# A change to a kernel

A Trainium2 kernel in Tile. Each change is traced through the code before it is run; then its result is given, and at the end why.

## The inputs

From the reference program:

~~~python
D_MODEL = 1024
BATCH = 1
SEQ = 512
DEPTH = 1
N_MEM = 256
GDN_HEADS = 8
GDN_DK = 128
GDN_DV = 128
GDN_KW = GDN_HEADS * GDN_DK
GDN_VW = GDN_HEADS * GDN_DV
SHORT_CONV = 4
CHUNK = 64
CONV_CH = D_MODEL
CONV_WIDTH = 31
XATTN_HEADS = 4
XATTN_HD = D_MODEL // XATTN_HEADS
D_FF = 2816
QKV_W = 2 * GDN_KW + GDN_VW
IN_SIZES = (QKV_W, GDN_VW, GDN_HEADS, GDN_HEADS, 2 * CONV_CH, 2 * D_MODEL)
IN_WIDTH = QKV_W + GDN_VW + 2 * GDN_HEADS + 2 * CONV_CH + 2 * D_MODEL
DN_ALPHA = (2 * DEPTH) ** 0.25
DN_BETA = (8 * DEPTH) ** -0.25
LN_EPS = 1e-5
RMS_EPS = 1e-6
_first_inputs = first_inputs
_narrow_inputs = first_inputs
HEAD_DIM = 64
RET_HEADS = 8
NSA_HEADS = 8
NSA_KV_HEADS = 2
NSA_GROUP = NSA_HEADS // NSA_KV_HEADS
D_RET = RET_HEADS * HEAD_DIM
D_NSA = NSA_HEADS * HEAD_DIM
D_MIX = D_RET + D_NSA
D_KV = NSA_KV_HEADS * HEAD_DIM
N_BRANCH = 3
RET_CHUNK = 128
ROPE_THETA = 10000.0
CMP_BLOCK = 32
CMP_STRIDE = 16
CMP_HIDDEN = 256
SLC_BLOCK = 64
SLC_TOPK = 16
EPS = 1e-6
def setup_inputs(seed=0):
    out = dict(first_inputs(seed))
    for name, value in second_inputs(seed + 1).items():
        if name != "x":
            out[name + "_2"] = value
    for name, value in third_inputs(seed + 2).items():
        if name != "x":
            out[name + "_3"] = value
    return out
def setup_inputs(seed=0):
    import zlib
    import numpy as np
    out = dict(_drawn_inputs(seed))
    spreads = {}
    factors = {'b_gate_3': 8.0}
    for name, (base, spread) in spreads.items():
        noise = np.random.default_rng([zlib.crc32(name.encode()), seed]).standard_normal(out[name].shape)
        drawn = base * np.exp(spread * noise) if base else spread * noise
        out[name] = __import__('jax').numpy.asarray(drawn.astype(out[name].dtype))
    for name, factor in factors.items():
        out[name] = (out[name] * factor).astype(out[name].dtype)
    return out
~~~

## The kernel

This version passes the check below. Parts that the changes do not touch are left out, as marked.

~~~python
# ... lines 1 to 6 stand in the diff
from concourse import mybir
from concourse._compat import with_exitstack
FT = mybir.dt.float32
FR = mybir.dt.float32r
AF = mybir.ActivationFunctionType
OP = mybir.AluOpType
AX = mybir.AxisListType
PSUM = bass.MemoryType.PSUM
DRAM = bass.MemoryType.DRAM
T = 512
D = 1024
FF = 2816
ALPHA = 2.0 ** 0.25
LN_EPS = 1e-5
# ... lines 21 to 28 stand in the diff
def shape_constants():
    f32 = np.float32
    p = np.arange(128)[:, None]
    j = np.arange(128)[None, :]
# ... lines 33 to 37 left out
    for i, b in enumerate((16, 32)):
        m[4 + i] = (p // (2 * b) == j // (2 * b)) & ((p // b) % 2 == 1) & ((j // b) % 2 == 0)
    m[6] = np.where(j <= p, 0.0, NEG)
    squares = np.ascontiguousarray(m.transpose(1, 0, 2))
# ... lines 42 to 44 left out
    decay = np.where(diff >= 0, np.exp(log_g[:, None, None] * np.maximum(diff, 0)), 0.0) * 0.125
    decay = decay.astype(f32)
# ... lines 47 to 71 left out
    return {
        "k_squares": squares, "k_decay": decay, "k_rope": np.ascontiguousarray(rope.astype(f32)),
# ... lines 74 to 76 left out
class Act:
    def __init__(self, make, per=2):
        self.make, self.per, self.tiles = make, per, {}
    def pair(self, i):
        if i not in self.tiles:
            self.tiles[i] = (self.make(), self.make())
        return self.tiles[i]
    def hi(self, k):
        return self.pair(k // self.per)[0][:, k % self.per]
    def lo(self, k):
        return self.pair(k // self.per)[1][:, k % self.per]
@with_exitstack
# ... lines 89 to 94 stand in the diff
        return f"{x}{n_names[0]}"
    cpool = ctx.enter_context(tc.tile_pool(name="cpool", bufs=1))
    ypool = ctx.enter_context(tc.tile_pool(name="ypool", bufs=6))
    dpool = ctx.enter_context(tc.tile_pool(name="dpool", bufs=1, space=DRAM))
    rpool = ctx.enter_context(tc.tile_pool(name="rpool", bufs=1))
    wpool = ctx.enter_context(tc.tile_pool(name="wpool", bufs=1, side="right"))
    xpool = ctx.enter_context(tc.tile_pool(name="xpool", bufs=4, side="right"))
    now = {"lo": V, "dq": S, ("sb", "wr"): (rpool, 2), ("sb", "wh"): (wpool, 4), ("sb", "wl"): (wpool, 4)}
    class room:
        def __init__(self, upper=(), **tags):
            self.sides = {"left": tags, "right": dict(upper)}
        def __enter__(self):
            self.stack = ExitStack()
            self.before = {t: now.get(("sb", t)) for tags in self.sides.values() for t in tags}
            for side, tags in self.sides.items():
                if tags:
                    pool = self.stack.enter_context(tc.tile_pool(name=nm("sb"), bufs=1, side=side, reuse_waits="tile"))
                    now.update({("sb", t): (pool, n) for t, n in tags.items()})
# ... lines 113 to 120 left out
        at = 0
# ... lines 122 to 125 left out
    def work(tag, shape, dt=FT):
        pool, n = now["sb", tag]
        return pool.tile(list(shape), dt, tag=tag, name=nm(tag), bufs=n)
    def slot(dt=FR, shape=(128, 2, T), tag="m"):
        return work(tag, shape, dt)
    def xslot():
        return xpool.tile([128, 4, T], FR, tag="x", name=nm("x"))
    def t2(shape=(128, T), dt=FT):
        return work("t2", shape, dt)
    def t1(shape=(128, 128), dt=FT):
        return ypool.tile(list(shape), dt, tag="t1", name=nm("t1"))
    def tiny(shape, tag="tiny"):
        return ypool.tile(list(shape), FT, tag=tag, name=nm(tag), bufs=24 if tag == "tiny" else 6)
    def bank(shape=(128, T), tag="pj"):
        turn = turns[tag]
        i = turn[0] + turn[2] % turn[1]
        turn[2] += 1
# ... lines 143 to 169 stand in the diff
                pass
    def seq(*gens):
        for g in gens:
            yield from g
    def interleave(*weighted):
        live = [[g, w, 0.0] for g, w in weighted]
        while live:
            it = min(live, key=lambda e: e[2] / e[1])
            before = pe_ns[0]
            try:
                next(it[0])
            except StopIteration:
                live.remove(it)
# ... lines 183 to 214 stand in the diff
    V.memset(nhalf, -0.5)
    cols = {}
    def columns(rows):
        r = t1()
        V.memset(r, 0.0)
        at = 0
        for key, src in rows:
            n, w = src.shape
            S.dma_start(r[at:at + n, :w], src)
            cols[key] = at
            at += n
        p = tbank((128, T))
        PE.transpose(p[:, :128], r, ident)
        c = cpool.tile([128, 128], FT, name=nm("cols"))
        A.copy(c, p[:, :128])
        for key, src in rows:
            cols[key] = c[:, cols[key]:cols[key] + src.shape[0]]
# ... lines 232 to 236 left out
        S.dma_start(t, bass.AP(tensor=ap.tensor, offset=ap.offset, ap=[[0, 128], [1, n]]))
# ... lines 238 to 241 left out
        S.dma_start(t, bass.AP(tensor=ap.tensor, offset=ap.offset, ap=[[0, 128], [1, D]]))
        return t
    def dram_w(name):
        ap = a[name]
        return ap.rearrange("o r c -> (o r) c") if len(ap.shape) == 3 else ap
    def split(src, hi, lo, eng=None):
        A.copy(hi, src)
        (eng or V).tensor_sub(lo, src, hi.bitcast(FT))
    def wload(src, k0, kn, c0, cn, eng=None):
        n = kn * cn
        raw, hi, lo = work("wr", (128, 1024)), work("wh", (128, 1024), FR), work("wl", (128, 1024), FR)
        rv, hv, lv = (t[:, :n].rearrange("p (k c) -> p k c", k=kn) for t in (raw, hi, lo))
        now["dq"].dma_start(rv, src[k0 * 128:(k0 + kn) * 128, c0:c0 + cn].rearrange("(k p) c -> p k c", p=128))
        split(raw[:, :n], hi[:, :n], lo[:, :n], eng or now["lo"])
        return hv, lv
# ... lines 257 to 264 left out
    def inv_sqrt(o, x, scale, eps, n):
        V.tensor_scalar(o, x, scale, eps, OP.mult, OP.add)
        G.tensor_tensor(o, o, nhalf[:, :n], OP.pow)
# ... lines 268 to 277 left out
    def feature_proj(src, c0, nf, act, nk, consume, tag="pj", group=2):
        f = 0
        while f < nf:
            n = min(group, nf - f)
            ps = [bank(tag=tag) for _ in range(n)]
            step = 8 // n if nk > 8 // n else nk
# ... lines 284 to 299 left out
        for src, c0, banks in jobs:
# ... lines 301 to 314 left out
    def token_proj(src, c0, cn, act, nk, consume, tail=0, start=0, fine=False):
        per = max(1, min(nk, 1024 // cn))
        chunks = [(k0, min(per, nk - k0)) for k0 in range(0, nk, per)]
        chunks = chunks[start // per:] + chunks[:start // per]
        last = (start or nk) - 1
        held = []
        ps = {} if tail >= len(chunks) else {tt: bank() for tt in range(4)}
# ... lines 322 to 344 left out
    x_dram, acts = {}, {}
    def residual(rows, tag="m"):
# ... lines 347 to 352 left out
    def block_out(act, nk, src, ys, alpha, norm, key, dest=None, tail=3, start=0, tag="m"):
# ... lines 354 to 356 left out
        acts[key] = new
        sts = []
        def first(tt, p):
            yh = ys[tt][:, :512]
            V.scalar_tensor_tensor(yh, yh, alpha, p, OP.mult, OP.add)
            if norm is not None:
                sts.append(tiny((128, 2, 6), "st"))
                V.bn_stats(sts[tt][:, 0], yh)
        def second(tt, p):
# ... lines 366 to 368 left out
            rows = None
            if dest is not None:
                rows = dest[tt * 128:(tt + 1) * 128]
            else:
                rows = dpool.tile([128, D], FT, name=nm("xd"))
                x_dram.setdefault(key, []).append(rows)
            plain = dest is None and key != "b1_4"
            def done(i):
# ... lines 377 to 396 left out
        yield from token_proj(src, 0, 512, act, nk, first, start=start)
        yield from token_proj(src, 512, 512, act, nk, second, tail=tail)
# ... lines 399 to 401 left out
        A.activation(z, y, AF.Square, accum_out=ss)
# ... lines 403 to 408 left out
    def swiglu(act, wg, gc, wu, uc, scale, h, f0, f1, first=None):
# ... lines 410 to 437 left out
    def ffn(act, wg, gc, wu, uc, wd, scale, res, norm, key, dest=None):
# ... lines 439 to 442 left out
        src = dram_w(wd)
        def part(c0):
            def consume(tt, p):
                y = ys[tt][:, c0:c0 + 512]
                V.scalar_tensor_tensor(y, y, ALPHA, p, OP.mult, OP.add)
            return consume
        for c0 in (0, 512):
# ... lines 450 to 465 left out
    def setup_columns():
# ... lines 467 to 471 left out
        taps = a["conv_dw_w"].rearrange("o j (c p) -> (o j c) p", p=128)
        for i in range(2):
            columns([(f"taps{i}", taps[i * 124:(i + 1) * 124])])
        q4 = a["gdn_conv_qkv"].rearrange("o j (c p) -> (o j c) p", p=128)
        columns([("q4", q4)])
        r = t2((128, 4, 2, 64))
        for i, n in enumerate(("q_norm_w_2", "k_norm_slc_2", "k_norm_win_2", "k_norm_cmp_2")):
            ap = a[n]
            S.dma_start(r[0:1, i], bass.AP(tensor=ap.tensor, offset=ap.offset, ap=[[64, 1], [0, 2], [1, 64]]))
        p = tbank((128, T))
        for i in range(4):
            PE.transpose(p[:, i:i + 1], r[0:1, i].rearrange("p a d -> p (a d)"), ident[0:1, 0:1])
        c = cpool.tile([128, 4], FT, name="c4")
        A.copy(c, p[:, :4])
        V.tensor_scalar(c[:, 0:1], c[:, 0:1], 0.125, None, OP.mult)
        for i, key in enumerate(("qn2", "ksn", "kwn", "kcn2")):
            cols[key] = c[:, i:i + 1]
        yield
    def tap31(j, c):
# ... lines 491 to 524 stand in the diff
            y = slot(FT, (128, D), "ma")
            st = tiny((128, 2, 6))
            ps = []
            for kk in range(2):
                p = tbank()
                for j in range(4):
                    c = 4 * kk + j
                    PE.transpose(p[:, j], cv["out"][c // 2][:, c % 2, tt * 128:(tt + 1) * 128], ident)
                A.copy(y[:, kk * 512:(kk + 1) * 512].rearrange("p (j d) -> p j d", j=4), p)
                V.bn_stats(st[:, kk], y[:, kk * 512:(kk + 1) * 512])
            mv = tiny((128, 2))
            V.bn_aggr(mv, st)
            r = tiny((128, 1))
            inv_sqrt(r, mv[:, 1:2], 1.0, LN_EPS, 1)
            V.tensor_scalar(y, y, mv[:, 0:1], r, OP.subtract, OP.mult)
            ys.append(y)
            yield
        cv["rows"] = ys
# ... lines 543 to 555 left out
    gd = {}
    def gdn_gates():
# ... lines 558 to 570 left out
        def sm(i):
# ... lines 572 to 600 left out
        gd["rows"] = dpool.tile([32, 128], FT, name="gcrow")
        S.dma_start(gd["rows"], row[:32])
        V.tensor_tensor(small[:, 3], pc[:, 32:64], small[:, 5], OP.subtract)
# ... lines 604 to 608 left out
        gd.update(rq=sm(6), beta=sm(0), ngc=sm(7), egc=sm(1), negc=sm(2), kd=sm(3), egl=sm(4))
        yield
    def four(x, h):
        return x[:, :, h:h + 1].to_broadcast([128, 4, 128])
    def gdn_start():
        ps = {i: bank() for i in (1, 0, 2)}
        gd["pre", 0] = ps
        yield from by_halves([(dram_w("w_in"), i * 1024, [ps[i]]) for i in (1, 0, 2)], acts["b1_1"])
# ... lines 617 to 630 stand in the diff
                turn(p[:, c], x[:, c], ident)
            return p
# ... lines 633 to 671 stand in the diff
                return cols["q4"][:, c:c + 1]
# ... lines 673 to 702 stand in the diff
            for c in range(2):
                ch = 2 * cc + c
                mm(p[:, c], kq[:, ch, 0], kq[:, ch])
            for c in range(2):
                ch = 2 * cc + c
# ... lines 708 to 751 stand in the diff
        def b4(m):
            return m[:, None, :].to_broadcast([128, 4, 128])
        for n in (16, 32, 64):
            pairs = [(slice(0, 128), slice(0, 128))]
            if n > 16:
                pairs = [(slice(i, i + n), slice(i + n, i + 2 * n)) for i in range(0, 128, 2 * n)]
                q = slice(0, pairs[-1][0].stop)
                p = bank(tag="gt", shape=(128, 4, 128))
# ... lines 760 to 766 stand in the diff
                    mm(p[r, c, q], mt[q, c, r], X[q, c, q])
            if n == 16:
                V.tensor_tensor(X, p, b4(lev[:, 0]), OP.mult)
# ... lines 770 to 776 stand in the diff
                    mm(p[q, c, r], X[r, c, q], Y[r, c, r])
            if n == 16:
                V.tensor_tensor(Y, Y, p, OP.subtract)
# ... lines 780 to 786 stand in the diff
            r = t1()
            if c:
                p = bank(tag="gt", shape=(128, 4, 128))
                mm(p[:, 0], kq[:, c, 0], Sx)
                mm(p[:, 1], kq[:, c, 1], Sx)
                V.scalar_tensor_tensor(r, p[:, 0], gd["negc"][:, c, h:h + 1], v[:, c], OP.mult, OP.add)
# ... lines 793 to 804 stand in the diff
            mm(p[:, 0], at[:, c], vn)
            if c < 3:
                Sn = t1()
                if c:
                    V.scalar_tensor_tensor(Sn, Sx, gd["egl"][:, c, h:h + 1], p[:, 1], OP.mult, OP.add)
                else:
                    A.copy(Sn, p[:, 1])
                Sx = Sn
            if c:
# ... lines 814 to 831 stand in the diff
            turn(p[:, c], o[:, c], ident)
        if h // 2 not in gd:
# ... lines 834 to 853 stand in the diff
        gd[key] = tiles
        def consume(f, p):
            if f % 2 == 0:
                tiles.append(slot(FT, tag=tag))
            b = 0.0 if bias is None else bias[:, f:f + 1]
            A.activation(tiles[f // 2][:, f % 2], p, AF.Sigmoid, bias=b)
        yield from feature_proj(w, c0, 8, act, 8, consume, bt, group)
# ... lines 861 to 867 left out
    def gated(key, w, act, nk, bias, tag="pj"):
        w = dram_w(w)
# ... lines 870 to 882 left out
        acts[ykey] = act
# ... lines 884 to 924 left out
        ps = [bank(tag=tag), bank(tag=tag)]
# ... lines 926 to 937 left out
    def soft(ps, P_, gate=None):
        m = tiny((128, 1))
        V.reduce_max(m, ps, axis=AX.X, negate=True)
        s_ = tiny((128, 1))
        A.activation(P_, ps, AF.Exp, bias=m, scale=1.0, accum_out=s_)
# ... lines 943 to 947 left out
    def cross_queries():
# ... lines 949 to 951 left out
        def consume(f, p):
            A.activation(qt.hi(f), p, AF.Copy, scale=1.0 / 16)
            V.scalar_tensor_tensor(qt.lo(f), p, 1.0 / 16, qt.hi(f).bitcast(FT), OP.mult, OP.subtract)
        ps = [bank() for _ in range(3)]
# ... lines 956 to 959 left out
    def cross_attention():
# ... lines 961 to 964 left out
        def unit(h, tt):
# ... lines 966 to 991 left out
        yield from staggered([unit(h, tt) for h in range(4) for tt in range(4)])
# ... lines 993 to 996 left out
        s_ = work(n2["sq"], (128, 8, 64))
# ... lines 998 to 1007 left out
        A.activation(hi, p, AF.Copy, scale=col)
        V.scalar_tensor_tensor(lo, p, col, hi.bitcast(FT), OP.mult, OP.subtract)
    def nsa_keys():
# ... lines 1011 to 1014 left out
        def consume(tt, p):
# ... lines 1016 to 1031 left out
    def nsa_queries():
# ... lines 1033 to 1036 left out
        def consume(tt, p):
            ts_ = slice(tt * 128, (tt + 1) * 128)
            pv = p.rearrange("p (h d) -> p h d", h=8)
            r = head_rms(pv, 8)
            q = work("o", (128, 8, 64))
            V.tensor_tensor(q, pv, r[:, :, None].to_broadcast([128, 8, 64]), OP.mult)
            pt = tbank()
            for j in range(4):
                PE.transpose(pt[:, j], q[:, 2 * j:2 * j + 2].rearrange("p u d -> p (u d)"), ident)
            qs = n2["q"].rearrange("p (j u) t -> p j u t", u=2)
            for u in range(2):
                ps, os_ = slice(u * 64, u * 64 + 64), slice(64 - u * 64, 128 - u * 64)
                A.activation(qs[ps, :, u, ts_], pt[ps], AF.Copy, scale=col[ps])
                V.scalar_tensor_tensor(qs[os_, :, u, ts_], pt[ps], col[ps], qs[ps, :, u, ts_].bitcast(FT),
                                       OP.mult, OP.subtract)
# ... lines 1052 to 1059 left out
        s_ = work(n2["sq"], (128, T))
# ... lines 1061 to 1071 left out
    def compress():
        w = dram_w("w_in_2")
        act = acts["b1_4"]
        for i, nmx in enumerate(("k", "v")):
# ... lines 1076 to 1084 left out
            def consume(f, p):
                for g in range(2):
                    for par in range(2):
                        ps_ = slice(par * 64, (par + 1) * 64)
                        src = p[g * 64:(g + 1) * 64, par:par + 1]
                        view = bass.AP(tensor=src.tensor, offset=src.offset,
                                       ap=[list(src.ap[0]), [2, 16], [16, 31]])
                        V.tensor_tensor(ff[ps_, :, g * 32:g * 32 + 31], view,
                                        pos[ps_, :, None].to_broadcast([64, 16, 31]), OP.add)
# ... lines 1094 to 1140 left out
    def nsa_attention():
# ... lines 1142 to 1261 left out
        units = []
# ... lines 1263 to 1268 left out
    def staggered(units):
        live, units = [], list(units)
# ... lines 1271 to 1280 left out
    def overlapped(units, depth):
        live = []
        units = list(units)
# ... lines 1284 to 1293 left out
    def ret_qk(key, c0):
# ... lines 1295 to 1297 left out
        def consume(tt, p):
# ... lines 1299 to 1312 left out
        yield from token_proj(w, c0, 512, act, 8, consume, tail=4, fine=True)
    def ret_v():
        w = dram_w("w_in_2")
        n2["rv"] = [slot(FT, tag="r") for _ in range(2)]
        def consume(tt, p):
            A.copy(n2["rv"][tt // 2][:, tt % 2], p)
        yield from token_proj(w, W2["rv"], 512, acts["b1_4"], 8, consume, tail=4, fine=True)
    def silu_proj(key, c0, tag, group=2):
        w = dram_w("w_in_2")
        tiles = []
        n2[key], n2[key, "done"] = tiles, 0
        def consume(f, p):
            n2[key, "done"] = f + 1
            if f % 2 == 0:
                tiles.append(slot(FT, tag=tag))
            A.activation(tiles[f // 2][:, f % 2], p, AF.Silu)
# ... lines 1329 to 1355 left out
    def ret_out(j):
# ... lines 1357 to 1359 left out
        of = work("of", (128, T))
# ... lines 1361 to 1366 left out
        on = work("of", (128, 8, 64))
# ... lines 1368 to 1380 left out
    def na_q():
        qs = n3["q"] = work("nq", (128, 8, T), FR)
        def consume(f, p):
            for u in range(2):
                ps, os_ = slice(u * 64, u * 64 + 64), slice(64 - u * 64, 128 - u * 64)
                for w in range(4):
                    src = p[ps].rearrange("p (r w c) -> p w r c", r=8, w=4)[:, w]
                    hi, lo = (qs[x, 2 * f + u, w * 128:(w + 1) * 128].rearrange("p (r c) -> p r c", r=8)
                              for x in (ps, os_))
                    A.activation(hi, src, AF.Copy, scale=0.125)
                    V.scalar_tensor_tensor(lo, src, 0.125, hi.bitcast(FT), OP.mult, OP.subtract)
        yield from feature_proj(dram_w("w_in_3"), 0, 4, acts["b2"], 8, consume)
    def na_k():
        kh, kl = work("nkh", (128, 8, T), FR), work("nkl", (128, 4, T), FR)
        n3["k"] = kh, kl
        def consume(f, p):
            for u in range(2):
                ps, os_ = slice(u * 64, u * 64 + 64), slice(64 - u * 64, 128 - u * 64)
                A.copy(kh[ps, 2 * f + u], p[ps])
                V.tensor_sub(kl[ps, f], p[ps], kh[ps, 2 * f + u].bitcast(FT))
                A.copy(kh[os_, 2 * f + u], p[ps])
        yield from feature_proj(dram_w("w_in_3"), 512, 4, acts["b2"], 8, consume)
    def na_v():
        v = n3["v"] = work("nv", (128, 4, 2, T))
        def consume(f, p):
            vf = work("vf", (128, 4, 8, 32))
            for w in range(4):
                src = p.rearrange("p (r c) -> p r c", r=8)[:, :, NA_FROM[w]:NA_FROM[w] + 32]
                if w % 2:
                    A.copy(vf[:, w], src)
                else:
                    V.tensor_copy(vf[:, w], src)
            for wp in range(2):
                pt = bank((128, 2, 2, 128), "tp")
                for w in range(2):
                    for c in range(2):
                        PE.transpose(pt[:, w, c], vf[:, 2 * wp + w, 4 * c:4 * c + 4].rearrange("p r c -> p (r c)"), ident)
                A.copy(v[:, 2 * wp:2 * wp + 2, :, f * 128:(f + 1) * 128], pt)
        yield from feature_proj(dram_w("w_in_3"), 1024, 4, acts["b2"], 8, consume)
    NA_STEP, NA_ROW, NA_HEAD = 528, 16 * 527, 8 * 16 * 527
    def rpb_tables():
        rows = dpool.tile([120, 64], FT, name="rpbrows")
# ... lines 1423 to 1427 left out
        src, dst = rows[0:1, 0:1], scr[0:1]
# ... lines 1429 to 1436 left out
        s_ = tiny((128, 2), "fsm")
# ... lines 1438 to 1461 left out
    def na_attention():
# ... lines 1463 to 1466 left out
        def opened(j):
            for hp in range(2):
                h = 2 * j + hp
                tab = work("tab", (128, 3, 8, 32))
                src = n3["scr"][0:1]
                for kind in range(3):
                    S.dma_start(tab[:, kind], bass.AP(tensor=src.tensor, offset=src.offset + h * NA_HEAD + 15 + 8 * kind,
                                                      ap=[[NA_STEP - 1, 128], [64, 8], [1, 32]]))
                    G.tensor_tensor(tab[:, kind], tab[:, kind], win[:, kind, None, :].to_broadcast([128, 8, 32]), OP.add)
                tabs[h] = tab
            yield
        def unit(j, w):
# ... lines 1479 to 1509 left out
        units = []
# ... lines 1511 to 1515 left out
    def mla_latents():
# ... lines 1517 to 1525 left out
        def consume(tt, p):
# ... lines 1527 to 1552 left out
        s_ = work("rp", (128, 8, 2, 2, 8))
# ... lines 1554 to 1621 left out
    with ffn_room():
# ... lines 1623 to 1628 left out
        first = ffn(acts["x"], "ffn1_wg", 0, "ffn1_wu", 0, "ffn1_wd", 0.5, x_dram["x"], ("ln1_g", "ln1_b"), "b1_1",
                    out if upto == 1 else None)
        for _ in range(4):
# ... lines 1632 to 1634 left out
        S.dma_start(cneg, a["k_squares"][:, 6])
        run(first)
    if upto == 1:
        return
    with ExitStack() as outer:
        outer.enter_context(room(dict(ma=12)))
        mark("gdn")
        with room(vk=6, mt=4, at=4, Y=4, X=2, pad=2, xr=3, sq=1, t2=4, sqc=1, gsmall=1, ub=1, yb=1, tb=1):
            sq, lev = work("xr", (128, 3, 128)), work("sqc", (128, 2, 128))
            S.dma_start(sq, a["k_squares"][:, 1:4])
            for i, j in enumerate((2, 4)):
                S.dma_start(lev[:, i], a["k_squares"][:, j])
            triu, ones, gneg, lev = sq[:, 0], sq[:, 2], lev[:, 0], lev[:, 1:2]
            zero = work("sq", (128, 4, 128))
            V.memset(zero, 0.0)
            for t in ("sm", "sy", "sx"):
                gd[t] = dpool.tile([64, BLOCK_STEP], FT, name=t)
            for t in ("sy", "sx"):
# ... lines 1653 to 1674 stand in the diff
            run(gate_proj("gcx", "w_in", 7184, acts["b1_1"], None, "mf"))
            run(split_o())
            run(interleave((gated("ga", "w_gdn_out", gd["oact"], 8, None), 1.0), (seq(conv_norm(), conv_act()), 0.5)))
            run(merge("y1", "ga", "gcx", "w_conv_out", cv["act"], 8, cols["bco"], "ma"))
            mark("mixout")
            run(block_out(acts["y1"], 8, dram_w("w_mix_out"), residual(x_dram["b1_1"], "mf"), ALPHA, ("ln2_g", "ln2_b"),
# ... lines 1681 to 1684 left out
    with room(dict(m=20), mf=6, t2=8):
        run(mem_rows(), cross_queries(), mem_k())
        banks(po=2, sc=2, tp=2, pj=2)
        run(mem_v(0))
        run(interleave((cross_attention(), 1.0), (mem_v(1), 1.5)))
        wide()
        mark("xo")
        run(block_out(acts["xo"], 8, dram_w("w_xo"), residual(x_dram["b1_2"], "mf"), ALPHA, ("ln3_g", "ln3_b"), "b1_3",
# ... lines 1693 to 1798 left out
~~~

## The check

Each version is built for the chip and then run in the instruction-level simulator with its race detector on. The run must end, and the outputs must be finite and agree with the reference within bounds. A version can fail by a data race, a semaphore race, a deadlock, NaN or inf, wrong values, a read of memory that it has not written, or a refusal by the build. The simulator fills memory that was never written with NaN and refuses most reads of bytes that still belong to an earlier tile. Tile gives a tile its slot at its first write; tiles of one tag take their slots in the order in which the code first writes them, while other ready work may be reordered; a deadlock over slots is found when the kernel is built.

## Change 1, to the kernel above

~~~diff
--- before.py
+++ after.py
@@ -1,6 +1,5 @@
 import math
 from contextlib import ExitStack
-from itertools import islice
 import numpy as np
 import concourse.bass as bass
 import concourse.tile as tile
@@ -21,8 +20,6 @@
 RMS_EPS = 1e-6
 NEG = -1e30
 MARKS = None
-CONV_LATER = 300
-BLOCKS_LATER = 100
 BLOCK_STEP = 16 * 128 + 16
 NA_FROM = (0, 8, 24, 32)
 NA_KIND = (2, 1, 1, 0)
@@ -89,6 +86,7 @@
 def kernel_body(ctx: ExitStack, tc: tile.TileContext, a: dict, out: bass.AP, upto=99):
     nc = tc.nc
     V, A, G, PE, S = nc.vector, nc.scalar, nc.gpsimd, nc.tensor, nc.sync
+    pe_ns, dve_ns = [0.0], [0.0]
     n_names = [0]
     def nm(x):
         n_names[0] += 1
@@ -143,27 +141,29 @@
         return pspool.tile(list(shape), FT, tag=f"bank{i}", name=nm("mm"), bufs=1)
     def tbank(shape=(128, 4, 128)):
         return bank(shape, "tp")
-    pe_ns = [0.0]
-    order = {"on": False, "last": None}
-    def placed(inst):
-        if order["on"]:
-            if order["last"] is not None:
-                tc.add_manual_dep(inst.ins, order["last"].name, mybir.DependencyInfo(
+    last = {}
+    def keep_order(start):
+        for inst in nc.cur_bb.bb.instructions[start:]:
+            if inst.engine == mybir.EngineType.SP:
+                continue
+            if inst.engine in last:
+                tc.add_manual_dep(inst, last[inst.engine].name, mybir.DependencyInfo(
                     mybir.DependencyClass.NoSync, mybir.DependencyReason.DATA), reason="order of emission")
-            order["last"] = inst.ins
-    def in_order(on):
-        order.update(on=on, last=None)
+            last[inst.engine] = inst
+            if inst.engine == mybir.EngineType.DVE:
+                n = math.prod(k for _, k in inst.outs[0].ap[1:])
+                dve_ns[0] = max(dve_ns[0], pe_ns[0]) + 180.0 + 1.1 * n
     def mm(o, lhsT, rhs, start=True, stop=True):
-        pe_ns[0] += 230.0
-        placed(PE.matmul(o, lhsT, rhs, start=start, stop=stop))
+        pe_ns[0] += 230.0 if rhs.shape[-1] <= 128 else 450.0
+        PE.matmul(o, lhsT, rhs, start=start, stop=stop)
     def mm3(o, lh, rh, start, stop):
         pe_ns[0] += 680.0
-        placed(PE.matmul(o, lh[1], rh[0], start=start, stop=False))
-        placed(PE.matmul(o, lh[0], rh[1], start=False, stop=False))
-        placed(PE.matmul(o, lh[0], rh[0], start=False, stop=stop))
+        PE.matmul(o, lh[1], rh[0], start=start, stop=False)
+        PE.matmul(o, lh[0], rh[1], start=False, stop=False)
+        PE.matmul(o, lh[0], rh[0], start=False, stop=stop)
     def turn(o, x, i):
         pe_ns[0] += 110.0
-        placed(PE.transpose(o, x, i))
+        PE.transpose(o, x, i)
     def run(*gens):
         for g in gens:
             for _ in g:
@@ -183,32 +183,55 @@
                 continue
             it[2] += pe_ns[0] - before + 50.0
             yield
-    later = []
-    def after(ns, work_):
-        later.append((pe_ns[0] + ns, work_))
-    def due(all_=False):
-        for i, (t, work_) in enumerate(later):
-            if all_ or t <= pe_ns[0]:
-                del later[i]
-                work_()
-                return True
+    procs, units, loaded, behind, background = [], [], [], [], [[], []]
+    def spawn(g, ns=0.0):
+        procs.append([pe_ns[0] + ns, g])
+    def split_ahead(n):
+        for u in ([u for u in units if u["may"]()] + units)[:n]:
+            if u["w"] is None:
+                u["w"] = wload(*u["src"])
+    def fill_dve():
+        while dve_ns[0] < pe_ns[0]:
+            todo = background[0] or background[1]
+            if not todo:
+                break
+            start = len(nc.cur_bb.bb.instructions)
+            todo.pop(0)()
+            keep_order(start)
+    def step():
+        due = [p for p in procs if p[0] <= pe_ns[0]]
+        if due:
+            p = min(due, key=lambda e: e[0])
+            ns = next(p[1], None)
+            if ns is None:
+                procs.remove(p)
+            else:
+                p[0] = pe_ns[0] + ns
+            return True
+        if not behind:
+            u = next((u for u in units if u["may"]()), None)
+            if u is not None:
+                units.remove(u)
+                if u["w"] is None:
+                    u["w"] = wload(*u["src"])
+                behind.append(u["body"](*u["w"]))
+                split_ahead(2)
+        if behind:
+            if next(behind[0], None) is None:
+                behind.pop()
+            return True
+        if procs:
+            pe_ns[0] = min(p[0] for p in procs)
+            return True
+        if background[0] or background[1]:
+            pe_ns[0] += 1000.0
+            return True
         return False
-    def phase(chain, filler, share):
-        filler, credit = iter(filler), 0.0
-        def fill():
-            before = pe_ns[0]
-            if not due() and next(filler, None) is None:
-                return None
-            return pe_ns[0] - before + 20.0
-        for _ in chain:
-            credit += share
-            while credit > 0:
-                took = fill()
-                if took is None:
-                    break
-                credit -= took
-        while fill() is not None:
-            pass
+    def unit(src, body, may=lambda: True):
+        units.append({"src": src, "body": body, "may": may, "w": None})
+    def until(flag):
+        while not flag():
+            yield 500.0
     ident = cpool.tile([128, 128], FT, name="ident")
     S.dma_start(ident, a["k_squares"][:, 0])
     nhalf = cpool.tile([128, 8], FT, name="nhalf")
@@ -491,34 +514,49 @@
         i = j * 8 + c
         return cols[f"taps{i // 124}"][:, i % 124:i % 124 + 1]
     cv = {}
-    def glu_conv(c0, c1):
+    def glu_conv(c):
         w = dram_w("w_in")
         act = acts["b1_1"]
-        for c in range(c0, c1):
+        ps = []
+        def taps(pad, o):
+            s_ = []
+            def first():
+                s_.append(bank(tag="cv"))
+                A.activation(s_[0], pad[:, 0:T], AF.Identity, bias=cols["convb"][:, c:c + 1], scale=tap31(0, c))
+            def tap(j):
+                V.scalar_tensor_tensor(s_[0] if j < 30 else o, pad[:, j:j + T], tap31(j, c), s_[0], OP.mult, OP.add)
+                if j == 30:
+                    cv["open"] -= 1
+            background[1].append(first)
+            background[1].extend([lambda j=j: tap(j) for j in range(1, 31)])
+        def consume():
             if c % 2 == 0:
                 cv.setdefault("out", []).append(slot(FT, tag="ma"))
-            ps = []
-            for base in (4112, 4112 + 1024):
-                p = bank()
-                h, l = wload(w, 0, 8, base + c * 128, 128)
-                for k in range(8):
-                    mm3(p, (h[:, k], l[:, k]), (act.hi(k), act.lo(k)), k == 0, k == 7)
-                    if k % 2:
-                        yield 1
-                ps.append(p)
             pad = work("pad", (128, T + 30))
-            V.memset(pad[:, :30], 0.0)
+            G.memset(pad[:, :30], 0.0)
             A.copy(pad[:, 30:], ps[0])
             sg = work("xr", (128, T))
             A.activation(sg, ps[1], AF.Sigmoid)
+            yield 1500.0
             G.tensor_tensor(pad[:, 30:], pad[:, 30:], sg, OP.mult)
-            o = cv["out"][c // 2][:, c % 2]
-            with tc.high_priority(-CONV_LATER):
-                s_ = bank(tag="cv")
-                A.activation(s_, pad[:, 0:T], AF.Identity, bias=cols["convb"][:, c:c + 1], scale=tap31(0, c))
-                for j in range(1, 31):
-                    V.scalar_tensor_tensor(s_ if j < 30 else o, pad[:, j:j + T], tap31(j, c), s_, OP.mult, OP.add)
-            yield 1
+            yield 1500.0
+            taps(pad, cv["out"][c // 2][:, c % 2])
+        def body(h, l):
+            p = bank()
+            for k in range(8):
+                mm3(p, (h[:, k], l[:, k]), (act.hi(k), act.lo(k)), k == 0, k == 7)
+                if k % 2:
+                    yield 1
+            ps.append(p)
+            if len(ps) == 2:
+                spawn(consume())
+        def may():
+            return cv.get("open", 0) < 2
+        def opened(h, l):
+            cv["open"] = cv.get("open", 0) + 1
+            yield from body(h, l)
+        unit((w, 0, 8, 4112 + c * 128, 128), opened, may)
+        unit((w, 0, 8, 4112 + 1024 + c * 128, 128), body, lambda: bool(ps))
     def conv_norm():
         ys = []
         for tt in range(4):
@@ -617,14 +655,17 @@
     def gdn_rows(h):
         w = dram_w("w_in")
         act = acts["b1_1"]
-        kq = slot(FT, (128, 4, 2, 128), "ma")
-        vk = slot(FT, (128, 2, 4, 128), "vk")
-        v, kdec = vk[:, 0], vk[:, 1]
-        left = [3]
+        tiles, left = [], [3]
+        def made():
+            if not tiles:
+                kq = slot(FT, (128, 4, 2, 128), "ma")
+                vk = slot(FT, (128, 2, 4, 128), "vk")
+                tiles.extend((kq, vk[:, 0], vk[:, 1]))
+            return tiles
         def ready():
             left[0] -= 1
             if not left[0]:
-                gd["rows", h] = kq, v, kdec
+                gd["rows", h] = tuple(tiles)
         def four_turned(x):
             p = tbank()
             for c in range(4):
@@ -633,39 +674,8 @@
         def squares(r, x):
             for c in range(4):
                 A.activation(t1(), x[:, c], AF.Square, accum_out=r[:, c:c + 1])
-        def of_v(x):
-            A.copy(v, four_turned(x))
-            ready()
-        def of_q(x):
-            r = tiny((128, 4))
-            squares(r, four_turned(x))
-            rq = gd["rq"][:, :, h]
-            V.tensor_scalar(rq, r, 128.0, 128.0 * RMS_EPS, OP.mult, OP.add)
-            G.tensor_tensor(rq, rq, nhalf[:, :4], OP.pow)
-            ready()
-        def of_k(x):
-            p = four_turned(x)
-            s_ = work("sq", (128, 4, 128))
-            A.copy(s_, p)
-            r = tiny((128, 4))
-            squares(r, s_)
-            inv_sqrt(r, r, 1.0, RMS_EPS, 4)
-            G.tensor_tensor(s_, s_, r[:, :, None].to_broadcast([128, 4, 128]), OP.mult)
-            def back():
-                A.copy(kq[:, :, 0], four_turned(s_))
-                G.tensor_tensor(kdec, s_, four(gd["kd"], h), OP.mult)
-                ready()
-            after(8000.0, back)
-        for i, then in ((1, of_k), (0, of_q), (2, of_v)):
-            if ("pre", h) in gd:
-                p = gd["pre", h][i]
-            else:
-                hw, lw = wload(w, 0, 8, i * 1024 + h * 128, 128)
-                p = bank()
-                for k in range(8):
-                    mm3(p, (hw[:, k], lw[:, k]), (act.hi(k), act.lo(k)), k == 0, k == 7)
-                    if k % 2:
-                        yield 1
+        def post(i, p):
+            kq, v, kdec = made()
             x = work("xr", (128, T))
             def tap(j):
                 c = j * 24 + i * 8 + h
@@ -673,30 +683,67 @@
             A.activation(x, p, AF.Copy, scale=tap(3))
             for d in range(1, 4):
                 V.scalar_tensor_tensor(x[:, d:], p[:, :T - d], tap(3 - d), x[:, d:], OP.mult, OP.add)
+            yield 4000.0
             xf = x.rearrange("p (c t) -> p c t", c=4)
             if i == 0:
                 A.activation(kq[:, :, 1], xf, AF.Silu)
                 xf = kq[:, :, 1]
             else:
                 A.activation(x, x, AF.Silu)
-            after(8000.0, lambda then=then, xf=xf: then(xf))
-            yield 1
+            yield 2500.0
+            q = four_turned(xf)
+            if i == 2:
+                A.copy(v, q)
+            elif i == 0:
+                r = tiny((128, 4))
+                squares(r, q)
+                yield 1500.0
+                rq = gd["rq"][:, :, h]
+                V.tensor_scalar(rq, r, 128.0, 128.0 * RMS_EPS, OP.mult, OP.add)
+                G.tensor_tensor(rq, rq, nhalf[:, :4], OP.pow)
+            else:
+                s_ = work("sq", (128, 4, 128))
+                A.copy(s_, q)
+                r = tiny((128, 4))
+                squares(r, s_)
+                yield 2000.0
+                inv_sqrt(r, r, 1.0, RMS_EPS, 4)
+                G.tensor_tensor(s_, s_, r[:, :, None].to_broadcast([128, 4, 128]), OP.mult)
+                yield 3500.0
+                A.copy(kq[:, :, 0], four_turned(s_))
+                G.tensor_tensor(kdec, s_, four(gd["kd"], h), OP.mult)
+            ready()
+        def body(i):
+            def project(hw, lw):
+                p = bank()
+                for k in range(8):
+                    mm3(p, (hw[:, k], lw[:, k]), (act.hi(k), act.lo(k)), k == 0, k == 7)
+                    if k % 2:
+                        yield 1
+                spawn(post(i, p))
+            return project
+        def may():
+            return h < 6 or ("done", h // 2 * 2 - 6) in gd
+        for i in (1, 0, 2):
+            if ("pre", h) in gd:
+                spawn(post(i, gd["pre", h][i]))
+            else:
+                unit((w, 0, 8, i * 1024 + h * 128, 128), body(i), may)
     def chunks(t, i):
         src = t[0:1, 0:1]
         return bass.AP(tensor=src.tensor, offset=src.offset + i * 32 * BLOCK_STEP,
                        ap=[[128, 128], [8 * BLOCK_STEP, 4], [1, 128]])
     def gdn_decay(h):
-        while ("rows", h) not in gd:
-            yield 1
         kq, v, kdec = gd["rows", h]
         dt_ = t2((128, 4, 128))
         src = gd["rows"][0:1, 0:1]
-        S.dma_start(dt_, bass.AP(tensor=src.tensor, offset=src.offset + h * 128, ap=[[0, 128], [1024, 4], [1, 128]]))
+        A.dma_start(dt_, bass.AP(tensor=src.tensor, offset=src.offset + h * 128, ap=[[0, 128], [1024, 4], [1, 128]]))
+        yield 4000.0
         G.tensor_tensor(dt_, dt_, gneg[:, None, :].to_broadcast([128, 4, 128]), OP.add)
+        yield 2500.0
         for c in range(4):
             A.activation(dt_[:, c], dt_[:, c], AF.Exp, bias=gd["ngc"][:, c, h:h + 1], scale=1.0)
-        yield 1
-        yield 1
+        yield 3000.0
         mt, at = work("mt", (128, 4, 128)), work("at", (128, 4, 128))
         for cc in range(2):
             p = bank(tag="gt", shape=(128, 2, 2, 128))
@@ -708,44 +755,50 @@
                 V.scalar_tensor_tensor(mt[:, ch], p[:, c, 0], gd["beta"][:, ch, h:h + 1], dt_[:, ch],
                                        OP.mult, OP.mult)
             V.tensor_tensor(at[:, 2 * cc:2 * cc + 2], p[:, :, 1], dt_[:, 2 * cc:2 * cc + 2], OP.mult)
-            yield 1
-        S.dma_start(chunks(gd["sm"], h % 2), mt)
+            yield 1500.0
+        A.dma_start(chunks(gd["sm"], h % 2), mt)
         gd["decay", h] = [mt, at]
-        yield 1
     def gdn_blocks(h):
         def blocks(t):
             src = t[0:1, 0:1]
             return bass.AP(tensor=src.tensor, offset=src.offset, ap=[[BLOCK_STEP, 64], [128, 16], [1, 16]])
         ub, yb, tb = work("ub", (64, 16, 16)), work("yb", (64, 16, 16)), work("tb", (64, 64))
-        S.dma_start(ub, blocks(gd["sm"]))
-        with tc.high_priority(-BLOCKS_LATER):
-            V.memset(yb, 0.0)
-            V.memset(yb.rearrange("p a b -> p (a b)")[:, ::17], 1.0)
-            for k in range(15, 0, -1):
-                t = tb[:, :k * (16 - k)].rearrange("p (i j) -> p i j", i=k)
-                V.tensor_tensor(t, ub[:, 0:k, k:k + 1].to_broadcast([64, k, 16 - k]),
-                                yb[:, k:k + 1, k:16].to_broadcast([64, k, 16 - k]), OP.mult)
-                V.tensor_tensor(yb[:, 0:k, k:16], yb[:, 0:k, k:16], t, OP.subtract)
-        S.dma_start(blocks(gd["sy"]), yb)
+        yield 3500.0
+        A.dma_start(ub, blocks(gd["sm"]))
+        G.memset(yb, 0.0)
+        G.memset(yb.rearrange("p a b -> p (a b)")[:, ::17], 1.0)
+        yield 4000.0
+        def column(k):
+            t = tb[:, :k * (16 - k)].rearrange("p (i j) -> p i j", i=k)
+            V.tensor_tensor(t, ub[:, 0:k, k:k + 1].to_broadcast([64, k, 16 - k]),
+                            yb[:, k:k + 1, k:16].to_broadcast([64, k, 16 - k]), OP.mult)
+            V.tensor_tensor(yb[:, 0:k, k:16], yb[:, 0:k, k:16], t, OP.subtract)
+        background[0].extend([lambda k=k: column(k) for k in range(15, 0, -1)])
+        yield from until(lambda: not background[0])
+        yield 1000.0
+        A.dma_start(blocks(gd["sy"]), yb)
         A.copy(ub, yb.rearrange("p a b -> p b a"))
-        S.dma_start(blocks(gd["sx"]), ub)
+        yield 1000.0
+        A.dma_start(blocks(gd["sx"]), ub)
+        yield 3500.0
+        yield from until(lambda: h == 0 or (("merged", h - 2) in gd and ("merged", h - 1) in gd))
         for t, s_ in (("Y", "sy"), ("X", "sx")):
             for i in range(2):
                 m = work(t, (128, 4, 128))
-                S.dma_start(m, chunks(gd[s_], i))
+                A.dma_start(m, chunks(gd[s_], i))
                 gd["decay", h + i].append(m)
-        yield 1
-    def gdn_ahead(h):
-        yield from interleave((gdn_decay(h), 1.0), (gdn_decay(h + 1), 1.0))
+        yield 4000.0
+    def gdn_pair(h):
+        yield from until(lambda: ("rows", h) in gd and ("rows", h + 1) in gd)
+        spawn(gdn_decay(h))
+        spawn(gdn_decay(h + 1), 700.0)
+        yield from until(lambda: ("decay", h) in gd and ("decay", h + 1) in gd)
         yield from gdn_blocks(h)
-    def gdn_heads(h, ahead):
-        live = [gdn_head(h), gdn_head(h + 1)]
-        while live:
-            live = [g for g in live if next(g, None) is not None]
-            next(ahead, None)
-            yield 1
-        for _ in ahead:
-            yield 1
+        yield from until(lambda: h == 0 or (("done", h - 2) in gd and ("done", h - 1) in gd))
+        spawn(gdn_head(h))
+        spawn(gdn_head(h + 1), 1000.0)
+        if h < 6:
+            spawn(gdn_pair(h + 2))
     def gdn_head(h):
         kq, v, kdec = gd["rows", h]
         mt, at, Y, X = gd["decay", h]
@@ -760,7 +813,7 @@
                 for c in range(4):
                     turn(p[q, c, q], Y[q, c, q], ident[q, q])
                 A.copy(X[q, :, q], p[q, :, q])
-                yield 1
+                yield 2000.0
             p = bank(tag="gt", shape=(128, 4, 128))
             for c in range(4):
                 for q, r in pairs:
@@ -770,7 +823,7 @@
             else:
                 for q, r in pairs:
                     A.copy(X[r, :, q], p[r, :, q])
-            yield 1
+            yield 2000.0
             p = bank(tag="gt", shape=(128, 4, 128))
             for c in range(4):
                 for q, r in pairs:
@@ -780,7 +833,8 @@
             else:
                 for q, r in pairs:
                     A.mul(Y[q, :, r], p[q, :, r], -1.0)
-            yield 1
+            yield 2000.0
+        gd["merged", h] = True
         o = t2((128, 4, 128))
         Sx = None
         for c in range(4):
@@ -793,12 +847,12 @@
                 A.activation(o[:, c], p[:, 1], AF.Copy, scale=gd["egc"][:, c, h:h + 1])
             else:
                 r = v[:, 0]
-            yield 1
+            yield 2000.0
             p = bank(tag="gt", shape=(128, 4, 128))
             mm(p[:, 0], Y[:, c], r)
             vn = t1()
             A.activation(vn, p[:, 0], AF.Copy, scale=gd["beta"][:, c, h:h + 1])
-            yield 1
+            yield 2000.0
             p = bank(tag="gt", shape=(128, 4, 128))
             if c < 3:
                 mm(p[:, 1], kdec[:, c], vn)
@@ -814,18 +868,21 @@
                 V.tensor_tensor(o[:, c], o[:, c], p[:, 0], OP.add)
             else:
                 A.copy(o[:, 0], p[:, 0])
-            yield 1
+            yield 2000.0
+        gd["late", h] = True
         r = tiny((128, 4))
         for c in range(4):
             A.activation(t1(), o[:, c], AF.Square, accum_out=r[:, c:c + 1])
+        yield 2000.0
         rq = gd["rq"][:, :, h]
         V.tensor_mul(r, r, rq)
         V.tensor_mul(r, r, rq)
         inv_sqrt(r, r, 1.0 / 128, RMS_EPS, 4)
+        yield 2000.0
         V.tensor_mul(r, r, rq)
         G.tensor_tensor(o, o, r[:, :, None].to_broadcast([128, 4, 128]), OP.mult)
-        while ("z", h) not in gd:
-            yield 1
+        yield 2500.0
+        yield from until(lambda: ("z", h) in gd)
         z = gd["z", h]
         p = bank(tag="gt", shape=(128, 4, 128))
         for c in range(4):
@@ -834,20 +891,32 @@
             gd[h // 2] = slot(FT, tag="ma")
         V.scalar_tensor_tensor(gd[h // 2][:, h % 2], p.rearrange("p a b -> p (a b)"), cols["gng"], z,
                                OP.mult, OP.mult)
-        yield 1
+        gd["done", h] = True
     def gdn_z(h):
-        w = dram_w("w_in")
         act = acts["b1_1"]
-        hw, lw = wload(w, 0, 8, 3072 + h * 128, 128)
-        p = bank()
-        for k in range(8):
-            mm3(p, (hw[:, k], lw[:, k]), (act.hi(k), act.lo(k)), k == 0, k == 7)
-            if k % 2:
-                yield 1
-        z = t2()
-        A.activation(z, p, AF.Silu)
-        gd["z", h] = z
-        yield 1
+        def body(hw, lw):
+            p = bank()
+            for k in range(8):
+                mm3(p, (hw[:, k], lw[:, k]), (act.hi(k), act.lo(k)), k == 0, k == 7)
+                if k % 2:
+                    yield 1
+            z = t2()
+            A.activation(z, p, AF.Silu)
+            gd["z", h] = z
+        unit((dram_w("w_in"), 0, 8, 3072 + h * 128, 128), body, lambda: ("merged", h) in gd)
+    def gdn_gate(f):
+        act = acts["b1_1"]
+        def body(hw, lw):
+            p = bank()
+            for k in range(8):
+                mm3(p, (hw[:, k], lw[:, k]), (act.hi(k), act.lo(k)), k == 0, k == 7)
+                if k % 2:
+                    yield 1
+            if f % 2 == 0:
+                gd.setdefault("ga", []).append(slot(FT, tag="ma"))
+            A.activation(gd["ga"][f // 2][:, f % 2], p, AF.Sigmoid)
+        unit((dram_w("w_in"), 0, 8, 6160 + f * 128, 128), body,
+             lambda: ("done", 3) in gd and (f < 2 or ("merged", 7) in gd and f < 6 or ("done", 7) in gd))
     def gate_proj(key, wname, c0, act, bias, tag="m", bt="pj", group=2):
         w = dram_w(wname)
         tiles = []
@@ -1653,22 +1722,22 @@
                 for i in range(2):
                     S.dma_start(chunks(gd[t], i), zero)
             now["lo"] = G
-            run(gdn_start(), gdn_gates(), gdn_rows(0))
-            while due(True):
-                pass
+            run(gdn_start(), gdn_gates())
             banks(pj=3, tp=1, gt=3, cv=1)
-            now["dq"] = A
-            in_order(True)
-            ga = gate_proj("ga", "w_in", 6160, acts["b1_1"], None, "ma")
-            phase((), seq(glu_conv(0, 1), gdn_rows(1), glu_conv(1, 2)), 0.0)
-            phase(gdn_ahead(0), seq(gdn_rows(2), gdn_rows(3), glu_conv(2, 3)), 1500.0)
-            phase(gdn_heads(0, gdn_ahead(2)), seq(gdn_rows(4), gdn_rows(5), glu_conv(3, 4), gdn_z(0), gdn_z(1)), 2600.0)
-            phase(gdn_heads(2, gdn_ahead(4)), seq(gdn_rows(6), gdn_rows(7), glu_conv(4, 5), gdn_z(2), gdn_z(3)), 2600.0)
-            phase(gdn_heads(4, gdn_ahead(6)), seq(glu_conv(5, 7), gdn_z(4), gdn_z(5), islice(ga, 9)), 2000.0)
-            phase(gdn_heads(6, iter(())), seq(glu_conv(7, 8), gdn_z(6), gdn_z(7), islice(ga, 9)), 1500.0)
-            in_order(False)
-            run(ga)
-            now.update(lo=V, dq=S)
+            gdn_rows(0)
+            spawn(gdn_pair(0))
+            for what in (glu_conv, 0), (gdn_rows, 1), (glu_conv, 1), (gdn_rows, 2), (gdn_rows, 3), (glu_conv, 2), \
+                    (gdn_rows, 4), (gdn_rows, 5), (gdn_z, 0), (gdn_z, 1), (glu_conv, 3), (gdn_rows, 6), (gdn_rows, 7), \
+                    (gdn_z, 2), (gdn_z, 3), (glu_conv, 4), (glu_conv, 5), (gdn_z, 4), (gdn_z, 5), (glu_conv, 6), \
+                    (gdn_z, 6), (gdn_z, 7), (glu_conv, 7), *[(gdn_gate, f) for f in range(8)]:
+                what[0](what[1])
+            while True:
+                fill_dve()
+                start = len(nc.cur_bb.bb.instructions)
+                if not step():
+                    break
+                keep_order(start)
+            now["lo"] = V
         wide()
         mark("mix2")
         with room(dict(m=10), mf=6, t2=5):
~~~

### Trace

1. Hunks in order.
- `islice`, `CONV_LATER` and `BLOCKS_LATER` are removed; `pe_ns` moves up, and `dve_ns` is added beside it.
- `keep_order` adds NoSync edges per engine (SP skipped) and reads `inst.outs[0].ap` for DVE. The `mm` cost changes and `placed` goes.
- `procs/units/behind/background` replace `later/phase`. `split_ahead` issues `wload` early (tags wr 2, wh 4, wl 4).
- `glu_conv(c)`: two units, `consume` (pad 2, xr 3, ma), taps deferred to `background[1]` on bank "cv"; the memset moves to G.
- `gdn_rows`: lazy kq (ma 12) and vk (6); `post` holds its pj bank and xr, sq, tp.
- `gdn_decay`: its DMAs move to A; t2 4, mt 4, at 4.
- `gdn_blocks`: DMAs on A, memsets on G, columns in `background[0]`, wait on "merged"; Y 4, X 2.
- `gdn_pair`, timed yields, and the flags merged/late/done.
- `gdn_z` and `gdn_gate` become units; "ga" tiles are in ma.
- Driver loop; `now["dq"]` stays S.

2. Operands. `G.memset` targets `pad` and `yb`, both SBUF. The A DMAs are plain fp32 copies. The `dt_` source leads with `[0, 128]`, a multiple of 16. `gdn_gate` reads columns 6160 + 128f, the last ending at 7184, where "gcx" starts. It passes no bias, where the old code passed 0.0. `gd["ga"][f // 2]` is appended on even f, and units with `may` true are taken in list order, so the index exists.

3. How can a deadlock now arise? Every non-SP engine is held to emission order. A tile whose slot is freed only by a later-emitted instruction on the engine that makes its first write closes a cycle. So does one freed by anything downstream of that engine. The tags walked below are tested against this.

4. Generator exits. `next(p[1], None)` returns None only at the end, since every yield carries a number. `body` ends after its last `yield 1` (in `gdn_rows` with `spawn(...)`), then pops. `cv["open"]` falls at `j == 30`. When only `until` procs remain, `pe_ns` jumps to the next due time and `fill_dve` drains the background. The Python loop therefore keeps moving as long as the flags get set.

5. wh/wl, 4 slots. Are more than 4 loaded weights held with matmuls unemitted? `split_ahead(2)` loads the first two of (allowed units + all units). A preloaded unit can be stranded when `may` turns false.
- Start: glu0a is taken. `opened` has not run yet, so open = 0 and the allowed list begins rows1k, rows1q; both are loaded. Held: 3.
- glu0a ends, `ps` is non-empty and glu0b is taken. Held: k, q, glu0b = 3.
- rows1k taken: ahead q, v. rows1q taken: ahead v, glu1a. rows1v taken: ahead glu1a, rows2k.
- glu1a taken: ahead rows2k, rows2q. glu1b taken: held 3.
- Near glu2a: open is 2 unless glu0's taps are done. If blocked, glu2a is skipped in the allowed list. If allowed it is preloaded, and open rises only through an earlier glu a-unit, which runs first.
- When rows5 v is taken with open = 2 and nothing else allowed, z0 and z1 or an earlier blocked glu2a are preloaded. Suppose glu2a and glu2b are stranded. The next allowed unit is glu2a itself or z0. Taking z0 loads it, with z1 ahead: held 4. The second ahead entry is `units[0]`, already loaded.
- With two stranded plus a taken unit plus two fresh allowed units the count is 5. That needs a wide unlock, such as `("done", 0)` releasing rows6 (three units) while two others stay blocked.
Whether that state occurs depends on `pe_ns`/`dve_ns` and is kept open.

6. xr, 3 slots. `sq = work("xr", (128, 3, 128))` holds `triu` and `ones`. Their readers are not printed outside `gdn_gates`, whose lines are left out. `gneg` lives in `sqc`. Head 0 spawns three `post`s at time t, taking three `x` tiles. The v tile is read by turns at t + 6500, and the k tile likewise. glu0's `consume` comes after two units, 16 × 680 = 10880 ns, so `sg` is written after all three are released in emission order. Later `post`s are 5440 apart and hold `x` for about 6500, so two overlap, plus one `sg` held 1500. Three suffice.

7. pj banks, 3 in rotation. The pre banks are read in `post`'s first segment, which is due before any unit starts, because `step` serves `due` first. glu a-bank: `ps[0]` is read only after the b-unit, and `lambda: bool(ps)` makes b first in the list right after a. `consume` is due at once. No bank is reused before its reader is emitted.

8. cv bank and pad. `background[1]` is FIFO, so `first` of c+1 follows tap 30 of c. `pad` has 2 slots and `open < 2` admits c+2 only after tap 30 of c is emitted. `out` is written at tap 30, and the loop ends only with the background empty, before `conv_norm`.

9. t2, 4 slots: `dt_` ×2, `o` ×2, `z` ×2. Heads 0/1 and `gdn_pair(2)` are spawned together.
- `dt_` of 2/3 live from t to about t + 12500.
- "merged" arrives after 8 yields of 2000, at t + 16000. Then come `o` ×2 and `z` ×2, four in all.
- `gdn_pair(4)` is spawned only after done 0 and 1.
- If rows 2/3 were late, `dt_` would overlap o/z. Rows 3 finishes after 13 units, about 71000 + 12000 ns. Pair 0 needs rows 1 at about 39000, then decay 12500 and blocks above 25000. Heads 0 therefore start near 77000 and merge near 93000 or later, against `dt_` living 83000–96000. `o` is first written at c = 0's third segment, and z needs 5440 after merged. The margin is narrow but favourable.

10. X has 2 slots. `until(... ("merged", h - 2) ... )` puts the X DMA after the last reader of X. Y: 4 slots, and pair h+4 starts after done h. mt/at: heads h, h+1 plus h+2, h+3 make 4.

11. DRAM reuse. `chunks(gd["sm"], h % 2)` for h+2 is written after blocks h read it, since the pair is spawned later. These are pool tiles reached through the tensor handle, and Tile waits on DMA completion for such accesses regardless of the queue.

12. vk 6: rows 6/7 wait on `("done", h // 2 * 2 - 6)` = done 0 only. Rows 7 needs head 1's slot and is three units (16000 ns) later, while head 1 trails by 1000. ma 12: kq ×6 live, conv out up to 4, `gd[h // 2]` up to 4, ga staged by done 3, merged 7 and done 7. At done 7: 4 + 4 + 4 = 12. At merged 7: kq 6, 7 (read until the c loop ends) + 4 + 3 + 3 ga = 12. `gd[3]` then waits for kq 6, whose readers precede it. At done 3: kq 4–7, 4, 2, 1 ga = 11; `gd[2]` makes 12. All fit.

13. Weighing. No data fault is found. The risks are slot cycles under the forced order: stranded weights (step 5) and t2 (step 9), both timing-dependent and neither shown to occur. The riskiest new access is the X reload, closed by the "merged" wait. A pass is expected, with a deadlock found at build as the alternative.

Verdict before the run: it passes the check (chance of passing: 57 in 100).

### Result

The version deadlocked.

~~~text
DeadlockException: Deadlock detected!
Tile wh757_4621 (needed by I-4624, InstTensorCopy from kernel.py::271) is waiting for a slot of tag 'wh' of pool 'wpool' (bufs=4); all of that tag's slots are held by wh619_3989, wh692_4367, wh741_4545, wh744_4551.
Tile wr831_5021 (needed by I-5024, InstDMACopy from kernel.py::277) is waiting for a slot of tag 'wr' of pool 'rpool' (bufs=2); all of that tag's slots are held by wr756_4620, wr818_4956.
If the tiles on a line above must be live at the same time, raise bufs= for their tag or give some of them another tag.
  line 1864, in kernel: with tile.TileContext(nc) as tc:
~~~

## Trying a fix

Step 5's open case: wh619, wh692, wh741 and wh744 fill all four slots while wh757 is needed; wr756 and wr818 wait behind it. `split_ahead` needs a cap on loaded units. Two sibling timing assumptions, steps 7 and 9, are closed by `half` first and `gdn_z`'s test.

~~~diff
--- before.py
+++ after.py
@@ -189,5 +189,5 @@
     def split_ahead(n):
         for u in ([u for u in units if u["may"]()] + units)[:n]:
-            if u["w"] is None:
+            if u["w"] is None and sum(e["w"] is not None for e in units) < n:
                 u["w"] = wload(*u["src"])
     def fill_dve():
@@ -555,7 +555,9 @@
         def opened(h, l):
             cv["open"] = cv.get("open", 0) + 1
+            units.sort(key=lambda u: u is not half)
             yield from body(h, l)
         unit((w, 0, 8, 4112 + c * 128, 128), opened, may)
         unit((w, 0, 8, 4112 + 1024 + c * 128, 128), body, lambda: bool(ps))
+        half = units[-1]
     def conv_norm():
         ys = []
@@ -904,5 +906,6 @@
             A.activation(z, p, AF.Silu)
             gd["z", h] = z
-        unit((dram_w("w_in"), 0, 8, 3072 + h * 128, 128), body, lambda: ("merged", h) in gd)
+        unit((dram_w("w_in"), 0, 8, 3072 + h * 128, 128), body,
+             lambda: ("merged", h) in gd and (h > 5 or all(("decay", h // 2 * 2 + i) in gd for i in (2, 3))))
     def gdn_gate(f):
         act = acts["b1_1"]
~~~

At most two waiting units and one running unit now hold weights, so three of four slots. The second glu unit directly follows the first, before the three pj banks wrap. `z` waits until the next pair's `dt_` tiles have had their last use, leaving two `o` and two `z` in t2. Neither wait closes a cycle of flags. The changed emission order may still expose another slot cycle, with ma reaching exactly 12. Chance of passing: 76 in 100.

The patched version passed the check.

The run confirms that the patched version builds and passes, but it was not run on a chip. The cap in `split_ahead` removes the reported fault, since weights then fill at most three of the four slots; the `half` sort and the `gdn_z` condition add order that this fault does not need, and no run tested either of them alone. Given up: some look-ahead, and `gdn_z` overlapping the next pair's decay. In the cause, "`wr756` and `wr818` wait behind it": they hold the two `wr` slots; `wr831` is the tile that waits for one.

## Why change 1 failed

With engines pinned to emission order, the weight tiles of waiting units, of the unit just taken and of its look-ahead must together fit the tag's `bufs`, unless a holder's matmuls can finish without the write that waits. The rule comes from `keep_order`, `split_ahead` and the message. Before the change, each `wload` in `glu_conv`, `gdn_rows` and `gdn_z` was directly followed by its own matmuls, so no weights were held for a gated unit.

On a chip. The build stops while the instructions are being ordered, so no program exists and nothing reaches a chip.

The trace in hindsight. Step 5 wrote down the overcount and left it "kept open"; step 13 then forecast a pass although no printed line bounded the held weights.

Step 5 treated a preloaded glu a-unit as safe because `open` "rises only through an earlier glu a-unit, which runs first". That rise is what can strand it: `split_ahead(2)` runs before `opened` raises `cv["open"]`, so taking one a-unit at `open` = 1 can split up to two later a-units that are then blocked. Three units allowed at one take are enough beside two stranded ones, and the eight `gdn_gate` units were not walked.

Step 7 said that `lambda: bool(ps)` makes the second glu unit first in the list. `step` takes the first allowed unit, and an earlier blocked one, such as a `gdn_z` unit, may have opened meanwhile. Step 9 rested on estimated times. The patched version orders both places, but its pass does not show that either would have failed.

To carry over. When a change prefetches into a tag with fixed `bufs` for work gated by a condition, and pins engines to emission order, count the worst case of held tiles (blocked, running, look-ahead). If it can exceed `bufs`, no line caps it, and every holder's last use is ordered behind the write that waits, expect a slot deadlock at build.
